# A change to a kernel

A Trainium2 kernel in raw Bass. Each change is traced through the code before it is run; then its result is given, and at the end why.

## The inputs

From the reference program:

~~~python
D_MODEL = 1024
BATCH = 1
SEQ = 1024
DEPTH = 1
GRID_W = 64
CTX_LEN = 256
CHUNK = 128
GMLP_HEADS = 4
GMLP_W = D_MODEL // 2
GMLP_DH = GMLP_W // GMLP_HEADS
MLSTM_HEADS = 4
MLSTM_W = D_MODEL // 2
MLSTM_DH = MLSTM_W // MLSTM_HEADS
D_MIX = GMLP_W + MLSTM_W
CONV_W = 3
N_EXPERTS = 16
EC_FACTOR = 2
D_EXPERT = 2 * D_MODEL
EPS = 1e-6
U_COL = 0
VG_COL = GMLP_W
Q_COL = 2 * GMLP_W
O_COL = Q_COL + MLSTM_W
K_COL = O_COL + MLSTM_W
PROJ_W = K_COL + 2 * MLSTM_W + 4 * MLSTM_HEADS
kernel_name = 'hybrid_gmlp_mlstm_expert_choice_dit_block'
_drawn_inputs = setup_inputs
def setup_inputs(seed: int = 0) -> dict:
    key = jax.random.key(seed)
    ks = jax.random.split(key, 22)
    nrm = lambda k, shape, s: jax.random.normal(k, shape, jnp.float32) * s
    f_bias = jnp.linspace(3.0, 6.0, MLSTM_HEADS, dtype=jnp.float32)
    return {
        'x': nrm(ks[0], (BATCH, SEQ, D_MODEL), 1.0),
        'c': nrm(ks[1], (BATCH, D_MODEL), 1.0),
        'ctx': nrm(ks[2], (BATCH, CTX_LEN, D_MODEL), 1.0),
        'c_ctx': nrm(ks[3], (D_MODEL,), 1.0),
        'w_mod': nrm(ks[4], (DEPTH, D_MODEL, 6 * D_MODEL), 0.5 * D_MODEL ** -0.5),
        'b_mod': nrm(ks[5], (DEPTH, 6 * D_MODEL), 0.02),
        'norm_mix_g': 1.0 + nrm(ks[6], (DEPTH, D_MODEL), 0.02),
        'w_in': nrm(ks[7], (DEPTH, D_MODEL, PROJ_W), D_MODEL ** -0.5),
        'conv_q': nrm(ks[8], (DEPTH, CONV_W, MLSTM_W), CONV_W ** -0.5),
        'conv_k': nrm(ks[9], (DEPTH, CONV_W, MLSTM_W), CONV_W ** -0.5),
        'b_igate': nrm(ks[10], (DEPTH, 2, MLSTM_HEADS), 0.1),
        'b_fgate': f_bias + nrm(ks[11], (DEPTH, 2, MLSTM_HEADS), 0.1),
        'gmlp_ws': nrm(ks[12], (DEPTH, GMLP_HEADS, CHUNK, CHUNK), CHUNK ** -0.5),
        'gmlp_bs': 1.0 + nrm(ks[13], (DEPTH, GMLP_HEADS, CHUNK), 0.02),
        'mlstm_norm_g': 1.0 + nrm(ks[14], (DEPTH, MLSTM_W), 0.02),
        'w_out': nrm(ks[15], (DEPTH, D_MIX, D_MODEL), D_MIX ** -0.5),
        'norm_ffn_g': 1.0 + nrm(ks[16], (DEPTH, D_MODEL), 0.02),
        'w_router': nrm(ks[17], (DEPTH, D_MODEL, N_EXPERTS), D_MODEL ** -0.5),
        'w_gate_e': nrm(ks[18], (DEPTH, N_EXPERTS, D_MODEL, D_EXPERT), D_MODEL ** -0.5),
        'w_up_e': nrm(ks[19], (DEPTH, N_EXPERTS, D_MODEL, D_EXPERT), D_MODEL ** -0.5),
        'w_down_e': nrm(ks[20], (DEPTH, N_EXPERTS, D_EXPERT, D_MODEL), D_EXPERT ** -0.5),
        'final_g': 1.0 + nrm(ks[21], (D_MODEL,), 0.02),
    }
def setup_inputs(seed=0):
    import zlib
    import numpy as np
    out = dict(_drawn_inputs(seed))
    spreads = {}
    factors = {'ctx': 16.374,
     'norm_mix_g': 7.75,
     'b_igate': 64.0,
     'gmlp_bs': 8.0,
     'mlstm_norm_g': 8.0,
     'norm_ffn_g': 8.0,
     'final_g': 7.372}
    for name, (base, spread) in spreads.items():
        noise = np.random.default_rng([zlib.crc32(name.encode()), seed]).standard_normal(out[name].shape)
        drawn = base * np.exp(spread * noise) if base else spread * noise
        out[name] = jnp.asarray(drawn.astype(out[name].dtype))
    for name, factor in factors.items():
        out[name] = (out[name] * factor).astype(out[name].dtype)
    return out
~~~

## The kernel

This version passes the check below. Parts that the changes do not touch are left out, as marked.

~~~python
import math
from contextlib import ExitStack
import concourse.bass as bass
from concourse import mybir
ALU = mybir.AluOpType
ACT = mybir.ActivationFunctionType
AX = mybir.AxisListType
F32 = mybir.dt.float32
F32R = mybir.dt.float32r
BF16 = mybir.dt.bfloat16
U32 = mybir.dt.uint32
P = 128
EPS = 1e-6
# ... lines 14 to 20 stand in the diff
    KT = D // P
    NT = T // P
    NTC = TC // P
    NE = w_router.shape[2]
    CAP = 2 * T // NE
    H = gmlp_ws.shape[1]
    W = H * P
    DE = w_gate_e.shape[3]
    ROWS = 32 + H
# ... lines 30 to 38 left out
    wout = w_out[0].rearrange("(k p) n -> p k n", p=P)
    Q0, O0, K0 = 2 * W, 3 * W, 4 * W
# ... lines 41 to 59 stand in the diff
            return st.enter_context(nc.sbuf_tensor(name, shape, dt))
        def sem(name):
            return es.enter_context(nc.semaphore(name))
        ring = sb(es, "ring", [P, MSLOT, KT, W])
        ident = sb(es, "ident", [P, P])
        ones = sb(es, "ones", [P, P])
# ... lines 66 to 74 stand in the diff
        idx_u = sb(es, "idx_u", [P, NE], U32)
        gatec = sb(es, "gatec", [P, NE])
        mx = ExitStack()
        ygT = sb(mx, "ygT", [P, H, T])
# ... lines 79 to 84 stand in the diff
        zrow = sb(m2, "zrow", [ROWS, TC])
        rowU = sb(m2, "rowU", [ROWS, TA])
# ... lines 87 to 99 left out
        mvg = sb(m2, "mvg", [P, NT, 2])
        rsd = sb(m2, "rsd", [P, NT, H])
        floorc = sb(m2, "floorc", [ROWS, 1])
        kT = sb(m2, "kT", [P, H, T])
# ... lines 104 to 109 left out
        hT = sb(pj, "hT", [P, KT, T])
# ... lines 111 to 114 left out
        wsT = sb(pj, "wsT", [P, H, P])
# ... lines 116 to 130 left out
        grow = sb(op, "grow", [P, D])
        a2row = sb(op, "a2row", [P, D])
        b2row = sb(op, "b2row", [P, D])
# ... lines 134 to 137 left out
        h2T = sb(op, "h2T", [P, 2, KT, P])
        sq = sb(op, "sq", [P, D])
# ... lines 140 to 161 left out
        ps = es.enter_context(nc.psum_tensor("ps", [P, 8, 512], F32))
# ... lines 163 to 167 left out
        vecs_in = sem("vecs_in")
        ws_in = sem("ws_in")
        bs_in = sem("bs_in")
# ... lines 171 to 177 stand in the diff
        xt_free = sem("xt_free")
        vec_t = sem("vec_t")
        vcol_ready = sem("vcol_ready")
# ... lines 181 to 187 stand in the diff
        lnf_ready = sem("lnf_ready")
        convk_done = sem("convk_done")
# ... lines 190 to 200 left out
        vgstat_ready = sem("vgstat_ready")
        vgroot_ready = sem("vgroot_ready")
# ... lines 203 to 224 left out
        hstat_ready = sem("hstat_ready")
        hroot_ready = sem("hroot_ready")
# ... lines 227 to 235 stand in the diff
        op_free = sem("op_free")
        x2_ready = sem("x2_ready")
# ... lines 238 to 273 left out
        def chain(eng, s):
            n = [0]
            def link(ins):
                n[0] += 1
                ins.then_inc(s, 1)
                eng.wait_ge(s, n[0])
            return link
        def two(a, b):
            return ps[:, a:b, :].rearrange("p b n -> p (b n)")
# ... lines 283 to 285 left out
        def eview(m):
            i = m // 2 % ESLOT
# ... lines 288 to 298 stand in the diff
        NVEC = at
        vecs = g2row[:, 0:P]
        wsraw = g2row[:, P:P + H * P].rearrange("p (h q) -> p h q", h=H)
        HALF = 512
        NH2 = T // HALF
        GROUPS = [("g", 0, 0)] + [("g", 1, h) for h in range(NH2)]
        for ct in range(H):
# ... lines 306 to 308 left out
        for kind in "uoq":
            GROUPS += [(kind, ct, h) for ct in range(H) for h in range(NH2)]
        GAT = {g: n for n, g in enumerate(GROUPS)}
        PIECE_OF = {"kc": ("in", K0), "k": ("in", K0), "vc": ("in", V0), "v": ("in", V0), "vg": ("in", W),
                    "u": ("in", 0), "o": ("in", O0), "q": ("in", Q0)}
        def block_of(d, j):
            if j == 0:
                return 0, TC
            c0 = j - 1 if d == 0 else NT - j
            return TC + c0 * P, TC + (c0 + 1) * P
        def run(t, d, j):
# ... lines 320 to 325 stand in the diff
        def chunk(s):
            j, d = STEPS[s]
            return j if d == 0 else NT - 1 - j
        CTXBANKS = ((4, 5), (6, 1))
        block = es.enter_context(nc.Block())
        @block.gpsimd
        def _(pool):
            link = chain(pool, pool_step)
            for t in range(4):
                src = cf[t * P:(t + 1) * P, :] if t < NTC else xf[(t - NTC) * P:(t - NTC + 1) * P, :]
                pool.dma_start(xs[:, t, :], src).then_inc(x_in[t], 16)
# ... lines 337 to 361 left out
            for n in range(4):
                src = w_in[0][:, G0 + H * n:G0 + H * (n + 1)].rearrange("(k p) n -> p k n", p=P)
                pool.dma_start(wg[:, :, 32 * n:32 * n + H], src).then_inc(gates_in, 16)
                b = (b_igate, b_fgate)[n // 2][0, n % 2].rearrange("(h a) -> h a", a=1)
                pool.dma_start(gbias[32 * n:32 * n + H, :], b).then_inc(gates_in, 16)
            pool.dma_start(bsb[:], gmlp_bs[0].partition_broadcast(P)).then_inc(bs_in, 16)
# ... lines 368 to 373 stand in the diff
            link(pool.memset(sel[:], 0.0))
# ... lines 375 to 379 left out
            link(last)
# ... lines 381 to 390 stand in the diff
                pool.wait_ge(h2_out[i], 16 * (NT // 2))
                pool.wait_ge(x2_out[i], 16 * (NT // 2))
            def gather(e):
                pool.sem_inc(pool_turn, 1)
                pool.indirect_dma_start(
                    out=xe[:, :], out_offset=None, in_=ffn_in,
                    in_offset=bass.IndirectOffsetOnAxis(ap=idx_e[:, 0:1], axis=0)).then_inc(xe_in, 16)
            def scatter(e):
                pool.wait_ge(yw_done, e + 1)
                pool.sem_inc(pool_turn, 1)
                pool.indirect_dma_start(
                    out=stream, out_offset=bass.IndirectOffsetOnAxis(ap=idx_e[:, 1:2], axis=0),
                    in_=yw[:, :], in_offset=None, compute_op=ALU.add).then_inc(added, 16)
# ... lines 404 to 416 left out
            scatter(NE - 1)
# ... lines 418 to 433 stand in the diff
                if m < 2 * GUC:
                    w, c0 = (w_gate_e, w_up_e)[m % 2], m // 2 * W
                    src = w[0][e, :, c0:c0 + W].rearrange("(k p) n -> p k n", p=P)
                    dst = eslot(m % ESLOT)
                else:
                    r0 = (m - 2 * GUC) * DK * P
                    src = w_down_e[0][e, r0:r0 + DK * P, :].rearrange("(k p) n -> p k n", p=P)
                    dst = eslot(m % ESLOT).rearrange("p k n -> p (k n)").rearrange("p (k n) -> p k n", k=DK)
                sp.dma_start(dst, src).then_inc(e_in[m % ESLOT], 16)
            for m in range(EC):
                if m < MSLOT:
                    sp.wait_ge(op_done, NT)
                elif m < ESLOT:
                    sp.wait_ge(ym_ready, 1)
                else:
                    sp.wait_ge(lo_done, 2 * (m - ESLOT + 1))
                load(0, m)
            with sp.Fori(1, NE) as e:
                for m in range(EC):
                    sp.wait_ge(lo_done, e * (2 * EC) + 2 * (m - ESLOT + 1))
                    load(e, m)
            sp.wait_ge(lo_done, 2 * EC * NE)
            sp.wait_ge(added, 16 * NE)
            for t in range(NT):
                sp.dma_start(finv[:, t, :], stream[t * P:(t + 1) * P, :]).then_inc(fin_in[t], 16)
            for t in range(NT):
                sp.wait_ge(fin_ready, t + 1)
                sp.dma_start(out[0][t * P:(t + 1) * P, :], finv[:, t, :]).then_inc(out_in, 16)
            sp.wait_ge(out_in, 16 * NT)
# ... lines 463 to 475 stand in the diff
                dst = hcT[:, :, t * P:(t + 1) * P] if t < NTC else hT[:, :, (t - NTC) * P:(t - NTC + 1) * P]
                b = 2 * (t % 2)
                act.activation(dst, two(b, b + 2).rearrange("p (k t) -> p k t", k=KT), ACT.Copy).then_inc(xt_free, 1)
            for t in range(NTC + NT):
# ... lines 480 to 482 left out
                link(act.activation(raw[:, 1:1 + D], xs[:, t % 4, :], ACT.Square, accum_out=stat[:, 0, t:t + 1]))
                act.activation(stat[:, 1, t:t + 1], stat[:, 0, t:t + 1], ACT.Sqrt, bias=epsc[:],
                               scale=1.0 / D).then_inc(ss_ready, 1)
# ... lines 486 to 497 stand in the diff
            act.wait_ge(gates_in, 8 * 16)
            for kind, blk, h in GROUPS[0:1 + NH2]:
                g = GAT[kind, blk, h]
                a, n = (0, TC) if blk == 0 else (TC + h * HALF, HALF)
                act.wait_ge(pj_done, g + 1)
                act.activation(rowU[:, a:a + n], ps[0:ROWS, g % 4, 0:n], ACT.Identity, bias=gbias[0:ROWS, :])
                act.activation(rowF[:, a:a + n], ps[64:64 + ROWS, g % 4, 0:n], ACT.Identity,
                               bias=gbias[64:64 + ROWS, :]).then_inc(pj_free, 1)
            act.wait_ge(nab_ready, 1)
            link(act.activation(rowB[:], rowB[:], ACT.Exp))
            act.activation(rowB[:], rowB[:], ACT.Ln, bias=1.0).then_inc(lnf_ready, 1)
            for ct in range(H):
                if ct >= 1:
                    act.wait_ge(convk_done, ct)
# ... lines 512 to 521 left out
            act.activation(kT[:, H - 1], kT[:, H - 1], ACT.Silu).then_inc(k_ready, 1)
# ... lines 523 to 528 left out
            act.activation(rowB[:, TC:TA], rowB[:, TC:TA], ACT.Exp, scale=-1.0, bias=floorc[:]).then_inc(rowe_ready, 1)
            act.wait_ge(roww_ready, 1)
            act.activation(rowU[:], rowU[:], ACT.Exp).then_inc(rowe_ready, 1)
            for n in range(NT):
                g = GAT["vg", n, 0]
                take(g, vg[:, n, :], ps[:, g % 4, :], ACT.Gelu_apprx_tanh)
            for ct in range(H):
                for h in range(NH2):
                    g = GAT["u", ct, h]
# ... lines 538 to 543 stand in the diff
                    take(g, ymT[:, ct, h * HALF:(h + 1) * HALF], ps[:, g % 4, :], ACT.Sigmoid)
            act.wait_ge(s_free, NT)
            for ct in range(H):
                if ct >= 1:
                    act.wait_ge(convq_done, ct)
# ... lines 549 to 551 left out
                if ct >= 1:
                    act.activation(qT[:, ct - 1], qT[:, ct - 1], ACT.Silu).then_inc(q_ready, 1)
            act.wait_ge(convq_done, H)
            act.activation(qT[:, H - 1], qT[:, H - 1], ACT.Silu).then_inc(q_ready, 1)
# ... lines 556 to 559 left out
            for s in range(NS + 1):
                if s < NS:
                    d, c0 = STEPS[s][1], chunk(s)
                    if s < NSU:
# ... lines 564 to 567 left out
                        act.activation(kt[:, s % 2], ps[:, 0, :].rearrange("p (h d) -> p h d", h=H),
                                       ACT.Copy).then_inc(kt_c, 1)
# ... lines 570 to 572 left out
                    for h in range(H):
                        last = act.activation(et[:, s % 2, h], ps[:, 2, h * P:(h + 1) * P], ACT.Exp,
                                              bias=colU[:, c0, 32 * d + h:32 * d + h + 1])
                    last.then_inc(e_done, 1)
                if s >= 1:
# ... lines 578 to 580 left out
                    act.activation(den[:, (s - 1) % 2, 0, :].rearrange("p (a b) -> p a b", a=2),
                                   ps[:, 4:6, 0:2 * V1].rearrange("p a (b v) -> p a b v", v=V1)[:, :, :, P],
# ... lines 583 to 593 stand in the diff
                    act.wait_ge(rt_done, t - 1)
                act.activation(h2T[:, t % 2], two(4, 6).rearrange("p (k t) -> p k t", k=KT),
                               ACT.Copy).then_inc(h2_c, 1)
            for t in range(NT):
                act.wait_ge(x2_ready, t + 1)
# ... lines 599 to 604 stand in the diff
                if t >= 1:
                    act.wait_ge(h2_ready, t)
                    act.dma_start(ffn_in[(t - 1) * P:t * P, :], h2[:, (t - 1) % 2, :]).then_inc(h2_out[(t - 1) % 2], 16)
                    feature_copy(t - 1)
            act.wait_ge(h2_ready, NT)
            act.dma_start(ffn_in[(NT - 1) * P:NT * P, :], h2[:, (NT - 1) % 2, :]).then_inc(h2_out[(NT - 1) % 2], 16)
# ... lines 611 to 646 left out
            for t in range(NT):
# ... lines 648 to 654 left out
                act.activation(stat[:, 1, t:t + 1], stat[:, 0, t:t + 1], ACT.Sqrt, bias=epsc[:],
                               scale=1.0 / D).then_inc(froot_ready, 1)
        @block.tensor
        def _(pe):
# ... lines 659 to 671 stand in the diff
                for k in range(KT):
# ... lines 673 to 693 stand in the diff
                    pe.wait_ge(pj_free, g - 3)
                o = ps[:, g % 4, :]
# ... lines 696 to 706 stand in the diff
                for k in range(KT):
                    if kind in ("vc", "v", "vg"):
                        src = hcT if kind == "vc" else hT
                        last = mm(o, src[:, k, i * P:(i + 1) * P], w[:, k, :], k == 0, k == KT - 1)
                    elif kind == "kc":
                        last = mm(o[:, 0:TC], w[:, k, i * P:(i + 1) * P], hcT[:, k, :], k == 0, k == KT - 1)
# ... lines 713 to 719 left out
            for n in range(NT):
                last = pe.transpose(ps[:, 4, n * ROWS:(n + 1) * ROWS], rowU[:, TC + n * P:TC + (n + 1) * P],
                                    ident[0:ROWS, 0:ROWS])
# ... lines 723 to 729 stand in the diff
                    pe.wait_ge(s_free, n - 1)
                for h in range(H):
                    last = mm(ps[:, 6 + n % 2, h * P:(h + 1) * P], vg[:, n, h * P:(h + 1) * P], wsT[:, h], True, True)
# ... lines 733 to 764 left out
            def front(s):
                d, c0 = STEPS[s][1], chunk(s)
# ... lines 767 to 790 left out
            def back(s):
                d, c0 = STEPS[s][1], chunk(s)
# ... lines 793 to 817 left out
            for s in range(NS):
# ... lines 819 to 857 stand in the diff
                    last = pe.transpose(ps[:, 4 + k // 4, k % 4 * P:(k % 4 + 1) * P],
                                        h2[:, t % 2, k * P:(k + 1) * P], ident[:])
# ... lines 860 to 939 left out
        def _(dve):
# ... lines 941 to 966 stand in the diff
            dve.wait_ge(lnf_ready, 1)
# ... lines 968 to 976 left out
            dve.nop().then_inc(rowU_ready, 1)
# ... lines 978 to 1002 left out
            dve.tensor_scalar(rowM[:, TC:TA], rowM[:, TC:TA], -1.0, None, ALU.mult).then_inc(rowx_ready, 1)
# ... lines 1004 to 1011 left out
            for ct in range(H):
                dve.wait_ge(pj_free, GAT["k", ct, NH2 - 1] + 1)
                link(conv(kTc[:, ct], rawc, TC, VROW["conv_k"], ct))
                conv(kT[:, ct], raw, T, VROW["conv_k"], ct).then_inc(convk_done, 1)
            dve.wait_ge(colU_t, 1)
# ... lines 1017 to 1023 stand in the diff
            last.then_inc(vgstat_ready, 1)
            dve.wait_ge(vgroot_ready, 1)
            link(dve.reciprocal(rsd[:, :, 0], rsd[:, :, 0]))
            for n in range(NT):
# ... lines 1028 to 1033 stand in the diff
                dve.wait_ge(s_done, n + 1)
                tmp = raw[:, 1 + n % 2 * W:1 + (n % 2 + 1) * W].rearrange("p (h t) -> p h t", h=H)
                link(dve.tensor_tensor(tmp, ps[:, 6 + n % 2, :].rearrange("p (h t) -> p h t", h=H), bsb[:], ALU.add))
                yv = ygT[:, :, n * P:(n + 1) * P]
                dve.tensor_tensor(yv, yv, tmp, ALU.mult).then_inc(s_free, 1)
# ... lines 1039 to 1042 left out
            for ct in range(H):
                dve.wait_ge(pj_free, GAT["q", ct, NH2 - 1] + 1)
                conv(qT[:, ct], raw, T, VROW["conv_q"], ct).then_inc(convq_done, 1)
# ... lines 1046 to 1066 left out
            def close_step(s):
                d, c0 = STEPS[s][1], chunk(s)
# ... lines 1069 to 1100 left out
            for s in range(NS + 1):
                if s < NS:
                    d, c0 = STEPS[s][1], chunk(s)
                    if s < NSU:
                        if s >= 2:
                            dve.wait_ge(su_done, s - 1)
                        weigh(vw[:, s % 2], NTC + c0, d).then_inc(vw_done, 1)
# ... lines 1108 to 1112 left out
                    dve.tensor_tensor(qs[:, s % 2], qT[:, :, c0 * P:(c0 + 1) * P],
                                      ps[:, 3, :].rearrange("p (h t) -> p h t", h=H), ALU.mult).then_inc(qs_done, 1)
                    dve.wait_ge(e_done, s + 1)
                    dve.tensor_tensor(st[:, s % 2], et[:, s % 2],
                                      ps[:, 1, :].rearrange("p (h t) -> p h t", h=H), ALU.mult).then_inc(st_done, 1)
                if s >= 1:
                    if s >= 3:
# ... lines 1120 to 1129 stand in the diff
                for h in range(H):
                    last = dve.tensor_scalar(hs[:, n, h], hs[:, n, h], mv[:, n, h, 0:1], rsd[:, n, h:h + 1],
                                             ALU.subtract, ALU.mult)
                last.then_inc(hn_ready, 1)
            for h in range(H):
                dve.wait_ge(hn_t, h + 1)
                last = dve.scalar_tensor_tensor(out=ymT[:, h], in0=two(2 * h, 2 * h + 2),
# ... lines 1137 to 1150 stand in the diff
                if t >= 2:
                    dve.wait_ge(h2_out[t % 2], 16 * (t // 2))
                    dve.wait_ge(h2_t, t - 1)
# ... lines 1154 to 1160 stand in the diff
                    dve.wait_ge(x2_out[t % 2], 16 * (t // 2))
                dve.tensor_tensor(x2[:, t % 2], two(2 * (t % 2), 2 * (t % 2) + 2), grow[:], ALU.mult).then_inc(op_free, 1)
                dve.wait_ge(xr_in[t % 2], 16 * (t // 2 + 1))
                dve.wait_ge(op_free, t + 1)
                dve.tensor_tensor(x2[:, t % 2], x2[:, t % 2], xr[:, t % 2], ALU.add).then_inc(x2_ready, 1)
# ... lines 1166 to 1252 left out
def kernel(**inputs):
# ... lines 1254 to 1257 left out
    arrays, args = {}, []
    for name in _INS:
        a = np.ascontiguousarray(inputs[name])
        arrays[f"in_{name}"] = a
        args.append(nc.dram_tensor(f"in_{name}", a.shape, mybir.dt.from_np(a.dtype), kind="ExternalInput").ap())
    shape = inputs["x"].shape
# ... lines 1264 to 1269 stand in the diff
~~~

## The check

Each version is built for the chip and then run in the instruction-level simulator with its race detector on. The run must end, and the outputs must be finite and agree with the reference within bounds. A version can fail by a data race, a semaphore race, a deadlock, NaN or inf, wrong values, a read of memory that it has not written, or a refusal by the build. The simulator fills memory that was never written with NaN and refuses most reads of bytes that still belong to an earlier tile.

## Change 1, to the kernel above

~~~diff
--- before.py
+++ after.py
@@ -14,7 +14,7 @@
 MASKED = -1e30
 def hybrid_block(nc, x, c, ctx, c_ctx, w_mod, b_mod, norm_mix_g, w_in, conv_q, conv_k, b_igate, b_fgate,
                  gmlp_ws, gmlp_bs, mlstm_norm_g, w_out, norm_ffn_g, w_router, w_gate_e, w_up_e,
-                 w_down_e, final_g, out, ffn_in, stream):
+                 w_down_e, final_g, out, ffn_in, stream, modrows):
     D = x.shape[2]
     T = x.shape[1]
     TC = ctx.shape[1]
@@ -41,19 +41,23 @@
     V0, G0 = K0 + W, K0 + 2 * W
     MODC = 6 * D // W
     MOD_A = 2 * D // W
-    PIECES = [("mod", i) for i in range(MOD_A)]
-    PIECES += [("in", K0), ("in", V0), ("in", W), ("in", 0), ("in", Q0), ("in", O0)]
-    PIECES += [("mod", i) for i in range(MOD_A, MODC)]
-    PIECES += [("out", 0), ("out", 1)]
-    PIECE = {p: n for n, p in enumerate(PIECES)}
-    NPIECE = len(PIECES)
+    MOD_B = MODC - MOD_A
     MSLOT = 2
+    MOD_ORDER = [0, 2, 1, 3]
+    PIECES = [(("mod", i), n % 2) for n, i in enumerate(MOD_ORDER)]
+    PIECES += [(("in", K0), 0), (("in", V0), 1)]
+    PIECES += [(("mod", MOD_A + i), 0) for i in range(4)] + [(("in", W), 0)]
+    PIECES += [(("mod", MOD_A + i), 1) for i in (4, 5)] + [(("in", 0), 1)]
+    PIECES += [(("mod", MOD_A + i), 0) for i in (6, 7)] + [(("in", O0), 0), (("in", Q0), 1)]
+    PIECES += [(("out", 0), 0), (("out", 1), 1)]
+    SLOT = dict(PIECES)
+    TURN = {p: sum(s == q for _, q in PIECES[:n + 1]) for n, (p, s) in enumerate(PIECES)}
     ESLOT = 4
     GUC = DE // W
     DK = KT * W // D
     DC = DE // P // DK
     EC = 2 * GUC + DC
-    assert EC % ESLOT == 0 and NPIECE % MSLOT == 0
+    assert EC % ESLOT == 0 and MOD_A == 4 and MOD_B == 8
     es = ExitStack()
     with es:
         def sb(st, name, shape, dt=F32):
@@ -66,9 +70,8 @@
         epsc = sb(es, "epsc", [P, 1])
         vcol = sb(es, "vcol", [P, P])
         scol = sb(es, "scol", [P, KT, 2])
-        mod = sb(es, "mod", [P, 6 * KT, 2])
+        mod = sb(es, "mod", [P, 2 * KT, 2])
         amix = sb(es, "amix", [P, KT, 2])
-        affn = sb(es, "affn", [P, KT])
         stat = sb(es, "stat", [P, 4, 16])
         g2row = sb(es, "g2row", [P, D])
         idx_f = sb(es, "idx_f", [P, NE])
@@ -79,6 +82,7 @@
         hcT = ygT[:, :, :].rearrange("p h t -> p (h t)")[:, 0:KT * TC].rearrange("p (k t) -> p k t", k=KT)
         ymT = sb(mx, "ymT", [P, H, T])
         xs = ymT[:, :, :].rearrange("p h t -> p (h t)").rearrange("p (s d) -> p s d", s=4)
+        macc = ymT[:, :, :].rearrange("p h t -> p (h t)").rearrange("p (i n) -> p i n", i=MOD_B)
         m2 = ExitStack()
         identb = sb(m2, "identb", [P, P], BF16)
         maskb = sb(m2, "maskb", [P, 2, H, P], BF16)
@@ -171,7 +175,19 @@
         gates_in = sem("gates_in")
         x_in = [sem(f"x_in{i}") for i in range(4)]
         piece_in = [sem(f"piece_in{i}") for i in range(MSLOT)]
-        piece_used = sem("piece_used")
+        moda_done = sem("moda_done")
+        moda_c = sem("moda_c")
+        moda_t = sem("moda_t")
+        moda_ready = sem("moda_ready")
+        macc_in = sem("macc_in")
+        macc_ready = sem("macc_ready")
+        modb_done = sem("modb_done")
+        modb_ready = sem("modb_ready")
+        modrows_out = sem("modrows_out")
+        g_in = sem("g_in")
+        s2_in = sem("s2_in")
+        g2_in = sem("g2_in")
+        a2_ready = sem("a2_ready")
         ss_ready = sem("ss_ready")
         xn_ready = sem("xn_ready")
         xt_ready = sem("xt_ready")
@@ -181,7 +197,8 @@
         scol_ready = sem("scol_ready")
         ws_t = sem("ws_t")
         wsT_ready = sem("wsT_ready")
-        h_ready = sem("h_ready")
+        h_even = sem("h_even")
+        h_odd = sem("h_odd")
         pj_done = sem("pj_done")
         pj_free = sem("pj_free")
         nab_ready = sem("nab_ready")
@@ -227,9 +244,6 @@
         hn_ready = sem("hn_ready")
         hn_t = sem("hn_t")
         ym_ready = sem("ym_ready")
-        dg_ready = sem("dg_ready")
-        row_t = sem("row_t")
-        row_c = sem("row_c")
         wr_in = sem("wr_in")
         xr_in = [sem(f"xr_in{i}") for i in range(2)]
         op_done = sem("op_done")
@@ -288,11 +302,12 @@
             v = (ring[:, i] if i < MSLOT else ring2[:, i - MSLOT]).rearrange("p k n -> p (k n)")
             n = KT * W // 2
             return v[:, m % 2 * n:(m % 2 + 1) * n]
-        def landed_piece(eng, n):
-            eng.wait_ge(piece_in[n % MSLOT], 16 * (n // MSLOT + 1))
+        def landed_piece(eng, piece):
+            eng.wait_ge(piece_in[SLOT[piece]], 16 * TURN[piece])
+        mrow = kT[:, :, 0:W]
         VROW = {}
         at = 0
-        for name, n in (("b_mod", 6 * KT), ("c", KT), ("c_ctx", KT), ("mix_g", KT), ("ffn_g", KT),
+        for name, n in (("b_mod", 6 * KT), ("c", KT), ("c_ctx", KT), ("mix_g", KT),
                         ("conv_q", 3 * H), ("conv_k", 3 * H), ("mlstm_g", H)):
             VROW[name] = at
             at += n
@@ -320,6 +335,7 @@
             a, b = block_of(d, j)
             v = t[32 * d:32 * d + H, a:b]
             return v if d == 0 else v[:, ::-1]
+        START = "t0 t1 t2 t3 r0 t4 t5 c0 r1 t6 t7 c1 r2 t8 t9 c2 r3 c3".split()
         STEPS = [(j, d) for j in range(NT) for d in range(2)]
         NS = len(STEPS)
         NSU = NS - 2
@@ -368,6 +384,12 @@
             for t in range(4, NTC + NT):
                 pool.wait_ge(xt_ready, t - 3)
                 pool.dma_start(xs[:, t % 4, :], xf[(t - NTC) * P:(t - NTC + 1) * P, :]).then_inc(x_in[t % 4], 16)
+            pool.wait_ge(xt_ready, NTC + NT)
+            link(pool.memset(macc[:], 0.0))
+            pool.dma_start(macc[0:1].rearrange("p i n -> p (i n)"),
+                           b_mod[0:1, MOD_A * W:MODC * W]).then_inc(macc_in, 16)
+            pool.wait_ge(modb_ready, MOD_B)
+            pool.dma_start(modrows, macc[0:1].rearrange("p i n -> p (i n)")).then_inc(modrows_out, 16)
             pool.wait_ge(pj_done, len(GROUPS))
             pool.wait_ge(q_ready, H)
             pool.wait_ge(s_free, NT)
@@ -381,10 +403,15 @@
             pool.sem_inc(sel_ready, 1)
             pool.wait_ge(ym_ready, 1)
             pool.dma_start(wr[:], w_router[0].rearrange("(k p) n -> p k n", p=P)).then_inc(wr_in, 16)
+            for dst, src, s in ((grow, modrows[:, 0:D], g_in), (b2row, modrows[:, D:2 * D], s2_in),
+                                (a2row, modrows[:, 2 * D:3 * D], s2_in), (sq, norm_ffn_g, s2_in),
+                                (g2row, modrows[:, 3 * D:4 * D], g2_in)):
+                pool.dma_start(dst[:], src[0].partition_broadcast(P)).then_inc(s, 16)
             for t in range(NT):
                 if t >= 2:
                     pool.wait_ge(x2_ready, t - 1)
                 pool.dma_start(xr[:, t % 2, :], xf[t * P:(t + 1) * P, :]).then_inc(xr_in[t % 2], 16)
+            pool.wait_ge(g2_in, 16)
             pool.wait_ge(idx_ready, 1)
             pool.dma_start(fgrow[:], final_g.partition_broadcast(P)).then_inc(fg_in, 16)
             for i in range(2):
@@ -418,16 +445,20 @@
             pool.wait_ge(added, 16 * NE)
         @block.sync
         def _(sp):
-            for n, (kind, c0) in enumerate(PIECES):
-                if n >= MSLOT:
-                    k0, i0 = PIECES[n - MSLOT]
-                    if k0 == "mod":
-                        sp.wait_ge(piece_used, i0 + 1)
+            before = {}
+            for (kind, c0), slot in PIECES:
+                if slot in before:
+                    k0, i0 = before[slot]
+                    if k0 == "mod" and i0 < MOD_A:
+                        sp.wait_ge(moda_done, MOD_ORDER.index(i0) + 1)
+                    elif k0 == "mod":
+                        sp.wait_ge(macc_ready, i0 - MOD_A + 1)
                     else:
                         sp.wait_ge(pj_done, 1 + max(g for g, v in enumerate(GROUPS) if PIECE_OF.get(v[0]) == (k0, i0)))
                 src = {"mod": lambda: wmod[:, :, c0 * W:(c0 + 1) * W], "in": lambda: win[:, :, c0:c0 + W],
                        "out": lambda: wout[:, :, c0 * W:(c0 + 1) * W]}[kind]()
-                sp.dma_start(ring[:, n % MSLOT], src).then_inc(piece_in[n % MSLOT], 16)
+                sp.dma_start(ring[:, slot], src).then_inc(piece_in[slot], 16)
+                before[slot] = kind, c0
             def eslot(m):
                 return ring[:, m] if m < MSLOT else ring2[:, m - MSLOT]
             def load(e, m):
@@ -463,13 +494,17 @@
         @block.scalar
         def _(act):
             link = chain(act, act_step)
-            rows = {"b_mod": b_mod[0], "c": c[0], "c_ctx": c_ctx, "mix_g": norm_mix_g[0], "ffn_g": norm_ffn_g[0],
+            rows = {"b_mod": b_mod[0], "c": c[0], "c_ctx": c_ctx, "mix_g": norm_mix_g[0],
                     "conv_q": conv_q[0].rearrange("j n -> (j n)"), "conv_k": conv_k[0].rearrange("j n -> (j n)"),
                     "mlstm_g": mlstm_norm_g[0]}
             for name, v in rows.items():
                 n = v.shape[0] // P
                 act.dma_start(vecs[VROW[name]:VROW[name] + n, :], v.rearrange("(r p) -> r p", p=P)).then_inc(vecs_in, 16)
             act.dma_start(wsraw[:], gmlp_ws[0].rearrange("h p q -> p h q")).then_inc(ws_in, 16)
+            act.wait_ge(vcol_ready, 1)
+            act.activation(scol[:].rearrange("p k c -> p c k"),
+                           vcol[:, VROW["c"]:VROW["c"] + 2 * KT].rearrange("p (c k) -> p c k", c=2),
+                           ACT.Silu).then_inc(scol_ready, 1)
             act.wait_ge(consts_in, 1)
             def norm_copy(t):
                 act.wait_ge(xt_ready, t + 1)
@@ -486,12 +521,15 @@
                 if t >= 1:
                     norm_copy(t - 1)
             norm_copy(NTC + NT - 1)
-            act.wait_ge(vcol_ready, 1)
-            act.activation(scol[:].rearrange("p k c -> p c k"),
-                           vcol[:, VROW["c"]:VROW["c"] + 2 * KT].rearrange("p (c k) -> p c k", c=2),
-                           ACT.Silu).then_inc(scol_ready, 1)
+            act.wait_ge(xt_free, NTC + NT)
+            for half in range(2):
+                act.wait_ge(moda_ready, 2 * half + 2)
+                for src, cond in ((hcT, 1), (hT, 0)):
+                    for k in range(half * KT // 2 + 1, (half + 1) * KT // 2, 2):
+                        act.activation(src[:, k], src[:, k], ACT.Identity, scale=amix[:, k, cond:cond + 1],
+                                       bias=mod[:, k, cond:cond + 1]).then_inc(h_odd, 1)
             act.wait_ge(ws_t, 1)
-            act.activation(wsT[:], ps[:, 5, :].rearrange("p (h q) -> p h q", h=H), ACT.Copy).then_inc(wsT_ready, 1)
+            act.activation(wsT[:], ps[:, 6, :].rearrange("p (h q) -> p h q", h=H), ACT.Copy).then_inc(wsT_ready, 1)
             def take(g, dst, src, f=ACT.Copy):
                 act.wait_ge(pj_done, g + 1)
                 act.activation(dst, src, f).then_inc(pj_free, 1)
@@ -538,6 +576,7 @@
                     take(g, ygT[:, ct, h * HALF:(h + 1) * HALF], ps[:, g % 4, :], ACT.Gelu_apprx_tanh)
             act.wait_ge(vgstat_ready, 1)
             act.activation(rsd[:, :, 0], mvg[:, :, 1], ACT.Sqrt, bias=epsc[:]).then_inc(vgroot_ready, 1)
+            act.wait_ge(modrows_out, 16)
             for ct in range(H):
                 for h in range(NH2):
                     g = GAT["o", ct, h]
@@ -583,11 +622,6 @@
                                    ACT.Abs).then_inc(abs_done, 1)
             act.wait_ge(hstat_ready, 1)
             act.activation(rsd[:], mv[:, :, :, 1], ACT.Sqrt, bias=epsc[:]).then_inc(hroot_ready, 1)
-            act.wait_ge(ym_ready, 1)
-            for r, dst in enumerate((grow, a2row, b2row, g2row)):
-                act.wait_ge(row_t, r + 1)
-                b = 4 + 2 * (r % 2)
-                act.activation(dst[:], two(b, b + 2), ACT.Copy).then_inc(row_c, 1)
             def feature_copy(t):
                 act.wait_ge(h2_t, t + 1)
                 if t >= 2:
@@ -599,6 +633,8 @@
                 act.dma_start(stream[t * P:(t + 1) * P, :], x2[:, t % 2, :]).then_inc(x2_out[t % 2], 16)
                 if t >= 1:
                     act.wait_ge(ss2_ready, t)
+                else:
+                    act.wait_ge(a2_ready, 1)
                 link(act.activation(sq[:], x2[:, t % 2, :], ACT.Square, accum_out=stat[:, 0, t:t + 1]))
                 act.activation(stat[:, 1, t:t + 1], stat[:, 0, t:t + 1], ACT.Sqrt, bias=epsc[:],
                                scale=1.0 / D).then_inc(ss2_ready, 1)
@@ -659,13 +695,9 @@
             def mm(o, l, r, start, stop):
                 return pe.matmul(o, l, r, start=start, stop=stop)
             pe.wait_ge(consts_in, 1)
-            pe.wait_ge(vecs_in, 16 * 8)
+            pe.wait_ge(vecs_in, 16 * 7)
             pe.transpose(ps[:, 4, 0:NVEC], vecs[0:NVEC, :], ident[0:NVEC, 0:NVEC]).then_inc(vec_t, 1)
-            pe.wait_ge(ws_in, 16)
-            for h in range(H):
-                last = pe.transpose(ps[:, 5, h * P:(h + 1) * P], wsraw[:, h], ident[:])
-            last.then_inc(ws_t, 1)
-            for t in range(NTC + NT):
+            def token_tile(t):
                 pe.wait_ge(xn_ready, t + 1)
                 if t >= 2:
                     pe.wait_ge(xt_free, t - 1)
@@ -673,21 +705,36 @@
                     last = pe.transpose(ps[:, 2 * (t % 2) + k // 4, k % 4 * P:(k % 4 + 1) * P],
                                         xs[:, t % 4, k * P:(k + 1) * P], ident[:])
                 last.then_inc(xt_ready, 1)
-            def modulation(i):
-                n = PIECE["mod", i]
-                landed_piece(pe, n)
+            def mod_rows(n):
+                piece = "mod", MOD_ORDER[n]
+                landed_piece(pe, piece)
+                if n == 1:
+                    pe.wait_ge(vcol_ready, 1)
+                if n >= 2:
+                    pe.wait_ge(moda_c, n - 1)
+                for k in range(KT):
+                    last = mm(ps[0:2, (6, 4)[n % 2], :], scol[:, k, :], ring[:, SLOT[piece], k, :],
+                              k == 0, k == KT - 1)
+                last.then_inc(moda_done, 1)
+            def mod_cols(n):
+                pe.wait_ge(moda_c, n + 1)
+                if n >= 2:
+                    pe.wait_ge(moda_ready, n - 1)
                 for ct in range(W // P):
-                    j = i * (W // P) + ct
-                    for k in range(KT):
-                        last = mm(ps[:, 7, 2 * j:2 * j + 2], ring[:, n % MSLOT, k, ct * P:(ct + 1) * P],
-                                  scol[:, k, :], k == 0, k == KT - 1)
-                last.then_inc(piece_used, 1)
-            pe.wait_ge(scol_ready, 1)
-            for i in range(MOD_A):
-                modulation(i)
-            pe.wait_ge(h_ready, 1)
+                    last = pe.transpose(ps[:, (7, 5)[n % 2], 2 * ct:2 * ct + 2], mrow[0:2, n, ct * P:(ct + 1) * P],
+                                        ident[0:2, 0:2])
+                last.then_inc(moda_t, 1)
+            for what in START:
+                {"t": token_tile, "r": mod_rows, "c": mod_cols}[what[0]](int(what[1:]))
+            pe.wait_ge(ws_in, 16)
+            for h in range(H):
+                last = pe.transpose(ps[:, 6, h * P:(h + 1) * P], wsraw[:, h], ident[:])
+            last.then_inc(ws_t, 1)
             pe.wait_ge(gates_in, 8 * 16)
             pe.wait_ge(xt_free, NTC + NT)
+            def features_ready(k, c):
+                half, n = k // (KT // 2), k % (KT // 2) // 2
+                pe.wait_ge((h_even, h_odd)[k % 2], half * KT // 2 + (KT // 4) * c + n + 1)
             def group(g):
                 kind, i, h = GROUPS[g]
                 if g >= 4:
@@ -696,11 +743,12 @@
                 if kind == "g":
                     src, a, n = (hcT, 0, TC) if i == 0 else (hT, h * HALF, HALF)
                     for k in range(KT):
+                        features_ready(k, min(i, 1))
                         last = mm(o[:, 0:n], wg[:, k, :], src[:, k, a:a + n], k == 0, k == KT - 1)
                     last.then_inc(pj_done, 1)
                     return
-                piece = PIECE[PIECE_OF[kind]]
-                w = ring[:, piece % MSLOT]
+                piece = PIECE_OF[kind]
+                w = ring[:, SLOT[piece]]
                 first = GROUPS[g - 1][0] == "g" or PIECE_OF[GROUPS[g - 1][0]] != PIECE_OF[kind]
                 if first:
                     landed_piece(pe, piece)
@@ -723,7 +771,14 @@
             last.then_inc(colU_t, 1)
             for g in range(GAT["vg", 0, 0], GAT["q", 0, 0]):
                 group(g)
+                i = g - GAT["u", 0, 0]
+                if 0 <= i < MOD_B:
+                    pe.wait_ge(macc_ready, i + 1)
+                    if i >= 3:
+                        pe.wait_ge(modb_ready, i - 2)
+                    mm(ps[0:1, 5 + i % 3, :], ones[:, 0:1], macc[:, i, :], True, True).then_inc(modb_done, 1)
             pe.wait_ge(vln_ready, 1)
+            pe.wait_ge(modb_ready, MOD_B)
             pe.wait_ge(wsT_ready, 1)
             for n in range(NT):
                 if n >= 2:
@@ -819,39 +874,27 @@
                 if s + 1 < NS:
                     front(s + 1)
                 back(s)
-                if s < MODC - MOD_A:
-                    modulation(MOD_A + s)
             for h in range(H):
                 pe.wait_ge(hn_ready, NT)
                 for n in range(NT):
                     last = pe.transpose(ps[:, 2 * h + n // 4, n % 4 * P:(n % 4 + 1) * P], hs[:, n, h], ident[:])
                 last.then_inc(hn_t, 1)
-            for r in range(4):
-                pe.wait_ge(dg_ready, r + 1)
-                if r >= 2:
-                    pe.wait_ge(row_c, r - 1)
-                for k in range(KT):
-                    last = mm(ps[:, 4 + 2 * (r % 2) + k // 4, k % 4 * P:(k % 4 + 1) * P], ones[:],
-                              h2T[:, r % 2, k], True, True)
-                last.then_inc(row_t, 1)
             def y_tile(k, t):
                 src = ygT if k < H else ymT
                 return src[:, k % H, t * P:(t + 1) * P]
             pe.wait_ge(ym_ready, 1)
-            pw = PIECE["out", 0]
-            landed_piece(pe, pw)
-            landed_piece(pe, pw + 1)
+            landed_piece(pe, ("out", 0))
+            landed_piece(pe, ("out", 1))
             def out_projection(t):
                 if t >= 2:
                     pe.wait_ge(op_free, t - 1)
                 for n in range(2):
                     for k in range(KT):
-                        last = mm(ps[:, 2 * (t % 2) + n, :], y_tile(k, t), ring[:, (pw + n) % MSLOT, k, :],
+                        last = mm(ps[:, 2 * (t % 2) + n, :], y_tile(k, t), ring[:, SLOT["out", n], k, :],
                                   k == 0, k == KT - 1)
                 last.then_inc(op_done, 1)
             def to_features(t):
                 pe.wait_ge(h2_ready, t + 1)
-                pe.wait_ge(row_c, 4)
                 if t >= 1:
                     pe.wait_ge(h2_c, t)
                 for k in range(KT):
@@ -941,26 +984,50 @@
             link = chain(dve, dve_step)
             dve.wait_ge(vec_t, 1)
             dve.tensor_copy(vcol[:, 0:NVEC], ps[:, 4, 0:NVEC]).then_inc(vcol_ready, 1)
-            for t in range(NTC + NT):
+            def token_norm(t):
                 dve.wait_ge(ss_ready, t + 1)
                 link(dve.reciprocal(stat[:, 2, t:t + 1], stat[:, 1, t:t + 1]))
                 dve.tensor_scalar(xs[:, t % 4, :], xs[:, t % 4, :], stat[:, 2, t:t + 1], None,
                                   ALU.mult).then_inc(xn_ready, 1)
-            def bias_cols(a, b):
-                bias = vcol[:, VROW["b_mod"] + a:VROW["b_mod"] + b].unsqueeze(2).to_broadcast([P, b - a, 2])
-                link(dve.tensor_tensor(mod[:, a:b, :], ps[:, 7, 2 * a:2 * b].rearrange("p (j c) -> p j c", c=2),
+            def mod_copy(n):
+                dve.wait_ge(moda_done, n + 1)
+                dve.tensor_copy(mrow[0:2, n, :], ps[0:2, (6, 4)[n % 2], :]).then_inc(moda_c, 1)
+            def mod_bias(n):
+                nc4 = W // P
+                a = MOD_ORDER[n] * nc4
+                bias = vcol[:, VROW["b_mod"] + a:VROW["b_mod"] + a + nc4].unsqueeze(2).to_broadcast([P, nc4, 2])
+                dve.wait_ge(moda_t, n + 1)
+                link(dve.tensor_tensor(mod[:, a:a + nc4, :],
+                                       ps[:, (7, 5)[n % 2], 0:2 * nc4].rearrange("p (j c) -> p j c", c=2),
                                        bias, ALU.add))
-            dve.wait_ge(vcol_ready, 1)
-            dve.wait_ge(piece_used, MOD_A)
-            bias_cols(0, 2 * KT)
-            mixg = vcol[:, VROW["mix_g"]:VROW["mix_g"] + KT].unsqueeze(2).to_broadcast([P, KT, 2])
-            link(dve.scalar_tensor_tensor(out=amix[:], in0=mod[:, KT:2 * KT, :], scalar=1.0, in1=mixg,
-                                          op0=ALU.add, op1=ALU.mult))
+                if a >= KT:
+                    k = a - KT
+                    mixg = vcol[:, VROW["mix_g"] + k:VROW["mix_g"] + k + nc4].unsqueeze(2).to_broadcast([P, nc4, 2])
+                    link(dve.scalar_tensor_tensor(out=amix[:, k:k + nc4], in0=mod[:, a:a + nc4, :], scalar=1.0,
+                                                  in1=mixg, op0=ALU.add, op1=ALU.mult))
+                dve.nop().then_inc(moda_ready, 1)
+            for what in START:
+                if what[0] == "t":
+                    token_norm(int(what[1:]))
+                elif what[0] == "r":
+                    mod_copy(int(what[1:]))
+                else:
+                    mod_bias(int(what[1:]))
             dve.wait_ge(xt_free, NTC + NT)
-            for k in range(KT):
-                dve.tensor_scalar(hcT[:, k], hcT[:, k], amix[:, k, 1:2], mod[:, k, 1:2], ALU.mult, ALU.add)
-                last = dve.tensor_scalar(hT[:, k], hT[:, k], amix[:, k, 0:1], mod[:, k, 0:1], ALU.mult, ALU.add)
-            last.then_inc(h_ready, 1)
+            for half in range(2):
+                dve.wait_ge(moda_ready, 2 * half + 2)
+                for src, cond in ((hcT, 1), (hT, 0)):
+                    for k in range(half * KT // 2, (half + 1) * KT // 2, 2):
+                        dve.tensor_scalar(src[:, k], src[:, k], amix[:, k, cond:cond + 1], mod[:, k, cond:cond + 1],
+                                          ALU.mult, ALU.add).then_inc(h_even, 1)
+            def mod_partial(i):
+                piece = "mod", MOD_A + i
+                landed_piece(dve, piece)
+                for k in range(KT):
+                    link(dve.scalar_tensor_tensor(out=macc[:, i, :], in0=ring[:, SLOT[piece], k, :],
+                                                  scalar=scol[:, k, 0:1], in1=macc[:, i, :],
+                                                  op0=ALU.mult, op1=ALU.add))
+                dve.nop().then_inc(macc_ready, 1)
             dve.wait_ge(pj_free, 1 + NH2)
             dve.scalar_tensor_tensor(out=rowB[:], in0=rowF[:], scalar=-1.0, in1=rowF[:], op0=ALU.mult,
                                      op1=ALU.min).then_inc(nab_ready, 1)
@@ -1017,7 +1084,13 @@
             dve.tensor_copy(colU[:], ps[:, 4, 0:NT * ROWS].rearrange("p (n r) -> p n r", n=NT)).then_inc(colU_ready, 1)
             dve.tensor_tensor(rowU[:, 0:TC], rowU[:, 0:TC], mend_t[:, 0:1].to_broadcast([ROWS, TC]), ALU.subtract)
             dve.tensor_tensor(lat(rowU), lat(rowU), per_block(mend_t), ALU.subtract).then_inc(roww_ready, 1)
+            dve.wait_ge(macc_in, 16)
+            for i in range(4):
+                mod_partial(i)
             for n in range(NT):
+                if n == NT - 2:
+                    for i in (4, 5):
+                        mod_partial(i)
                 dve.wait_ge(pj_free, GAT["vg", n, 0] + 1)
                 link(dve.bn_stats(bns[:, n, 0, :], vg[:, n, :]))
                 last = dve.bn_aggr(mvg[:, n, :], bns[:, n, 0, :])
@@ -1028,6 +1101,11 @@
                 last = dve.tensor_scalar(vg[:, n, :], vg[:, n, :], mvg[:, n, 0:1], rsd[:, n, 0:1],
                                          ALU.subtract, ALU.mult)
             last.then_inc(vln_ready, 1)
+            for i in (6, 7):
+                mod_partial(i)
+            for i in range(MOD_B):
+                dve.wait_ge(modb_done, i + 1)
+                last = dve.tensor_copy(macc[0:1, i, :], ps[0:1, 5 + i % 3, :]).then_inc(modb_ready, 1)
             dve.wait_ge(bs_in, 16)
             dve.wait_ge(pj_free, GAT["u", H - 1, NH2 - 1] + 1)
             for n in range(NT):
@@ -1120,10 +1198,6 @@
                         dve.wait_ge(state_up, min(s - 2, NSU))
                     close_step(s - 1)
             dve.nop().then_inc(hstat_ready, 1)
-            dve.wait_ge(piece_used, MODC)
-            bias_cols(2 * KT, 6 * KT)
-            link(dve.scalar_tensor_tensor(out=affn[:], in0=mod[:, 4 * KT:5 * KT, 0], scalar=1.0,
-                                          in1=vcol[:, VROW["ffn_g"]:VROW["ffn_g"] + KT], op0=ALU.add, op1=ALU.mult))
             dve.wait_ge(hroot_ready, 1)
             link(dve.reciprocal(rsd[:], rsd[:]))
             for n in range(NT):
@@ -1137,14 +1211,6 @@
                                                 scalar=vcol[:, VROW["mlstm_g"] + h:VROW["mlstm_g"] + h + 1],
                                                 in1=ymT[:, h], op0=ALU.mult, op1=ALU.mult)
             last.then_inc(ym_ready, 1)
-            dve.wait_ge(ym_ready, 1)
-            for r, col in enumerate((lambda k: mod[:, 2 * KT + k, 0:1], lambda k: affn[:, k:k + 1],
-                                     lambda k: mod[:, 3 * KT + k, 0:1], lambda k: mod[:, 5 * KT + k, 0:1])):
-                if r >= 2:
-                    dve.wait_ge(row_t, r - 1)
-                for k in range(KT):
-                    last = dve.tensor_scalar(h2T[:, r % 2, k], ident[:], col(k), None, ALU.mult)
-                last.then_inc(dg_ready, 1)
             def normed(t):
                 dve.wait_ge(ss2_ready, t + 1)
                 link(dve.reciprocal(stat[:, 2, t:t + 1], stat[:, 1, t:t + 1]))
@@ -1154,7 +1220,11 @@
                 link(dve.scalar_tensor_tensor(out=h2[:, t % 2], in0=x2[:, t % 2], scalar=stat[:, 2, t:t + 1],
                                               in1=a2row[:], op0=ALU.mult, op1=ALU.mult))
                 dve.tensor_tensor(h2[:, t % 2], h2[:, t % 2], b2row[:], ALU.add).then_inc(h2_ready, 1)
-            dve.wait_ge(row_c, 4)
+            dve.wait_ge(s2_in, 3 * 16)
+            dve.scalar_tensor_tensor(out=a2row[:], in0=a2row[:], scalar=1.0, in1=sq[:], op0=ALU.add,
+                                     op1=ALU.mult).then_inc(a2_ready, 1)
+            dve.wait_ge(a2_ready, 1)
+            dve.wait_ge(g_in, 16)
             for t in range(NT):
                 dve.wait_ge(op_done, t + 1)
                 if t >= 2:
@@ -1264,6 +1334,7 @@
     out = nc.dram_tensor("out_0", shape, F32, kind="ExternalOutput").ap()
     ffn_in = nc.dram_tensor("ffn_in", shape[1:], F32, kind="Internal").ap()
     stream = nc.dram_tensor("stream", shape[1:], F32, kind="Internal").ap()
-    hybrid_block(nc, *args, out, ffn_in, stream)
+    modrows = nc.dram_tensor("modrows", (1, 4 * shape[2]), F32, kind="Internal").ap()
+    hybrid_block(nc, *args, out, ffn_in, stream, modrows)
     r = run_bass_kernel_spmd(nc, [arrays], core_ids=[0])
     return r.results[0]["out_0"]
~~~

### Trace

**Step 1. The diff in order.**
- Signature and tail: a DRAM tensor `modrows` (1 × 4096).
- `PIECES`: entries now carry an explicit slot. `SLOT` and `TURN` replace `PIECE`. `MOD_B` = 8.
- Buffers: `mod` shrinks, `affn` goes, `macc` is a view over `ymT` (as is `xs`), `mrow` is a view over `kT`.
- Semaphores: `moda_*`, `macc_*`, `modb_*`, `modrows_out`, `g_in`, `s2_in`, `g2_in`, `a2_ready`, `h_even` and `h_odd` are added; `piece_used`, `h_ready`, `dg_ready`, `row_t` and `row_c` go.
- Vector rows: `ffn_g` is dropped.
- Pool: memset of `macc`, bias load, `modrows` store, later broadcasts into `grow`, `b2row`, `a2row`, `sq`, `g2row`.
- SP: new waits per slot.
- ACT: the `scol` Silu moves ahead of the token tiles, odd k of `hT`/`hcT` are modulated here, `wsT` is read from bank 6, `modrows_out` is awaited before the `o` groups, and `a2_ready` before the first square.
- PE: `START` interleaves token tiles, `mod_rows` (banks 6, 4) and `mod_cols` (banks 7, 5). A one-row matmul into banks 5 to 7 follows each `u` group.
- DVE: the matching `START` loop, even k, `mod_partial`, copies from banks 5 to 7, and the `a2row` product.

**Step 2. Vector rows and `scol`.** Seven DMAs (b_mod, c, c_ctx, mix_g, conv_q, conv_k, mlstm_g) give 112 = `16 * 7`. NVEC = 48+8+8+8+12+12+4 = 100, within 128 rows. Does PE read `scol` too early, now that `pe.wait_ge(scol_ready, 1)` is gone? `r0` follows `t3`, whose `pe.wait_ge(xn_ready, t + 1)` needs 4. That count rests on `ss_ready`, incremented by ACT instructions behind the Silu, and the Trainium skill's PSUM page calls the ScalarE queue strict FIFO. The Silu has therefore finished before `r0`.

**Step 3. Banks during START.** Bank 4 holds the vector transpose until `vcol_ready`, and `mod_rows(1)` waits for that. `mod_rows(2)` reuses bank 6 after `moda_c` ≥ 1, `mod_rows(3)` reuses bank 4 after ≥ 2. `mod_cols(2)` reuses bank 7 after `moda_ready` ≥ 1, `mod_cols(3)` bank 5 after ≥ 2. The gMLP weight transposes enter bank 6 after `mod_cols(2)` waited for `moda_c` ≥ 3. The banks are covered.

**Step 4. Order of START.** PE and DVE walk the same list. `c0` on PE needs `moda_c` 1, which DVE gives at `r0`, before its own `c0`. `t4` on PE needs `xt_free` 3; ACT gives that in `norm_copy(2)`, before tile 4. The order t0–t3, r0, t4, t5, c0, r1 onward, to c3, runs through.

**Step 5. Modulated features.** `MOD_ORDER` = 0, 2, 1, 3, so `moda_ready` 2 means shift and scale for k 0 to 3 are in place, and 4 means all of them. Within a half, `h_even` counts two for `hcT`, then two for `hT`. `features_ready(2, 1)` waits for 0+2+1+1 = 4, and `features_ready(7, 1)` for 4+2+1+1 = 8. Both match the producers.

**Step 6. Ring turns.** Slot 0 takes mod0, mod1, K0, mod4 to mod7, W, mod10, mod11, O0, out0. Slot 1 takes mod2, mod3, V0, mod8, mod9, piece 0, Q0, out1. mod1 waits for `moda_done` 1, mod3 for 2, K0 for 3, V0 for 4. mod5 waits for `macc_ready` 1, W for 4. mod9 waits for 5, the `u` piece for 6, and mod10 for the last `vg` group. Each refill waits for the reader of its previous occupant.

**Step 7. `macc` start.** `xs` shares these bytes. Pool waits for `xt_ready` 10 before the memset, the memset is linked before the bias DMA, and DVE waits for `macc_in` 16. All reads of `xs` precede `xt_ready` 10, so the first partial sum reads settled bytes.

**Step 8. The PE loop after each group.** GROUPS places 4 × 2 = 8 `u` groups together, before `o` and `q`. So `i = g - GAT["u", 0, 0]` is 0 to 7 exactly on the `u` groups.
- i = 0: group u0, then `macc_ready` 1. DVE supplied that before its `vg` loop. Bank 5.
- i = 1, 2: `macc_ready` 2 and 3, banks 6 and 7.
- i = 3: group u3, `macc_ready` 4, then `pe.wait_ge(modb_ready, i - 2)`, which is `modb_ready` ≥ 1. Bank 5 is reused.

Who raises `modb_ready` to 1? The printed increment is DVE's `last = dve.tensor_copy(macc[0:1, i, :], ps[0:1, 5 + i % 3, :]).then_inc(modb_ready, 1)`.

**Step 9. What stands before that copy on DVE.** The order is `mod_partial` 0 to 3; `bn_stats` for n = 0 to 5; `mod_partial` 4 and 5; n = 6 and 7; `vgstat_ready`; `dve.wait_ge(vgroot_ready, 1)`; the normalisation, `vln_ready`; `mod_partial` 6 and 7; and only then the copies. Pieces 4 and 5 are available as step 6 shows, so DVE does reach the `vgroot_ready` wait.

**Step 10. What stands before `vgroot_ready` on ACT.** ACT first executes the nested loop `take(g, ygT[:, ct, h * HALF:(h + 1) * HALF], ...)` over all eight `u` groups. Only after it come `act.wait_ge(vgstat_ready, 1)` and the Sqrt with `.then_inc(vgroot_ready, 1)`. Each `take` waits for `pj_done` ≥ g + 1, so ACT needs u4 to u7 from PE.

PE stopped behind u3 and has not issued u4. ACT takes u0 to u3 and waits for u4. DVE waits for `vgroot_ready`. The cycle is PE (`modb_ready` 1) → DVE (`vgroot_ready` 1) → ACT (`pj_done` of u4) → PE.

**Step 11. Could something break the cycle?** The PE wait is in the same instruction stream as group u4, ahead of it. Pool stands at `pool.wait_ge(modb_ready, MOD_B)` and supplies nothing here. SP stands at mod11, waiting for `macc_ready` 7. That count comes from `mod_partial(6)`, also behind `vgroot_ready`. Even without the bank wait, i = 6 would need that same `macc_ready` 7 before u7 is issued, so a second cycle sits behind the first.

**Step 12. Remaining places.** `modrows` is stored after `modb_ready` 8, and ACT holds back its writes of `ymT` with `modrows_out`. The broadcasts follow `ym_ready`, and `sq` is protected by `a2_ready`. None of these is reached before the stop.

**Step 13. Weighing.** No race showed in the part that runs before the `u` groups; the left-out lines there are not judged. The three-engine cycle depends on no timing: every schedule leads PE to `modb_ready` ≥ 1 with u4 unissued. The forecast is a hang in the middle of the `u` projections.

Verdict before the run: it deadlocks (chance of passing: 3 in 100).

### Result

The version deadlocked.

~~~text
DeadlockException: Deadlock detected!
simulate(): machine quiescent with 58 timeline(s) still parked — deadlock:
  core 0 I-118: parked on SemWait { wait: SyncWait { sync_type: semaphore, id: 122, ant_name: Some("modb_ready"), wait_mode: sem_ge_imm, wait_value: Some(8), wait_reg: None }, receive_overhead_ns: 8 }
  core 0 I-1853: parked on SemWait { wait: SyncWait { sync_type: semaphore, id: 122, ant_name: Some("modb_ready"), wait_mode: sem_ge_imm, wait_value: Some(1), wait_reg: None }, receive_overhead_ns: 29 }
  core 0 I-259: parked on SemWait { wait: SyncWait { sync_type: semaphore, id: 120, ant_name: Some("macc_ready"), wait_mode: sem_ge_imm, wait_value: Some(7), wait_reg: None }, receive_overhead_ns: 0 }
[cut]
~~~

## Trying a fix

Steps 8 to 11 found it. I-1853, waiting for `modb_ready` 1, is PE at i = 3; I-118, waiting for 8, is Pool; I-259, waiting for `macc_ready` 7, is SP. The list is cut. Raising `vgroot_ready` before ACT's `u` takes opens both cycles and keeps the interleaving.

~~~diff
--- before.py
+++ after.py
@@ -571,10 +571,10 @@
                 g = GAT["vg", n, 0]
                 take(g, vg[:, n, :], ps[:, g % 4, :], ACT.Gelu_apprx_tanh)
+            act.wait_ge(vgstat_ready, 1)
+            act.activation(rsd[:, :, 0], mvg[:, :, 1], ACT.Sqrt, bias=epsc[:]).then_inc(vgroot_ready, 1)
             for ct in range(H):
                 for h in range(NH2):
                     g = GAT["u", ct, h]
                     take(g, ygT[:, ct, h * HALF:(h + 1) * HALF], ps[:, g % 4, :], ACT.Gelu_apprx_tanh)
-            act.wait_ge(vgstat_ready, 1)
-            act.activation(rsd[:, :, 0], mvg[:, :, 1], ACT.Sqrt, bias=epsc[:]).then_inc(vgroot_ready, 1)
             act.wait_ge(modrows_out, 16)
             for ct in range(H):
~~~

`vgstat_ready` needs only the `vg` takes and partials 0 to 5, all independent of `u` takes. DVE then passes `vgroot_ready`, finishes partials 6 and 7, and copies rows as PE supplies `modb_done`; Pool can store `modrows` before the `o` takes. The Sqrt touches only `rsd`. The main risk is a race or wrong value in the later broadcasts, which the hang hid; their printed waits look complete. Chance of passing: 83 in 100.

The patched version passed the check.

The run confirms that the earlier Sqrt removes the deadlock and that the broadcasts pass; the patched version was not run on a chip. It cures the fault and keeps PE's interleaving. It gives up overlap: no `u` take may start before `vgstat_ready`. "The Sqrt touches only `rsd`" is false: it also reads `mvg` and `epsc`. PE's eight one-row matmuls could instead follow u7, before the `o` groups; that was not run.

## Why change 1 failed

The deciding rule comes from the code: each engine's waits stand in program order, so no wait may depend, directly or through other engines, on something that stands behind it in its own stream. Before the change PE waited for `vln_ready` only after the whole loop of groups, with every `u` group issued. The cycle holds at any timing, so a chip would hang too. The Trainium skill's debugging page names an unsatisfiable set of semaphore waits as a cause of hangs.

The trace in hindsight. The forecast was right, for the true cause: step 8 found the wait ahead of u4, and steps 9 and 10 closed the ring.

Recounted and holding: steps 2 (NVEC 100, `vecs_in` 112), 5 (4 and 8), 6 (the ring turns) and 8 (`i` = 0 to 7).

Step 2's claim that the Silu "has therefore finished" infers completion from FIFO order; the pass is consistent with it.

The second cycle named in step 11 is absent from the patched version too. `mod_partial(6)` still stands behind the DVE wait, but the Sqrt no longer waits for any `u` group.

To carry over. When a change inserts a wait for another engine's result into an engine's stream, follow that result back through everything standing before it on each engine. Check that none of it needs work that stands behind the new wait.
